# A change to a kernel

A Trainium2 kernel in Tile for eight cores. Each change is traced through the code before it is run; then its result is given, and at the end why.

## The inputs

From the reference program:

~~~python
D_MODEL = 1024
BATCH = 1
SEQ = 512
DEPTH = 2
N_MIXERS = 2
FOURIER_GROUPS = 4
FOURIER_GROUP_DIM = D_MODEL // FOURIER_GROUPS
RET_HEADS = 4
RET_QK_DIM = D_MODEL // RET_HEADS
RET_V_DIM = 2 * RET_QK_DIM
RET_CHUNK = 128
ROPE_BASE = 10000.0
D_FF = -(-8 * D_MODEL // (3 * 256)) * 256
EPS = 1e-6
kernel_name = "hybrid_fourier_retention_adaln_encoder"
_drawn_inputs = setup_float32
def setup_float32(seed: int = 0) -> dict:
    key = jax.random.key(0)
    ks = jax.random.split(key, 14)
    D, F = D_MODEL, D_FF
    n_four = len(range(0, DEPTH, N_MIXERS))
    n_ret = len(range(1, DEPTH, N_MIXERS))
    ret_in_w = 2 * RET_HEADS * RET_QK_DIM + 2 * RET_HEADS * RET_V_DIM
    ret_v_w = RET_HEADS * RET_V_DIM
    nrm = lambda k, shape, s: jax.random.normal(k, shape, jnp.float32) * s
    return {
        "x": nrm(ks[0], (BATCH, SEQ, D), 1.0),
        "c": nrm(ks[1], (BATCH, D), 1.0),
        "w_ada": nrm(ks[2], (DEPTH, D, 6 * D), 0.5 * D ** -0.5),
        "b_ada": nrm(ks[3], (DEPTH, 6 * D), 0.01),
        "norm_mix_g": 1.0 + nrm(ks[4], (DEPTH, D), 0.02),
        "norm_ffn_g": 1.0 + nrm(ks[5], (DEPTH, D), 0.02),
        "w_fourier_out": nrm(ks[6], (n_four, D, D), D ** -0.5),
        "w_ret_in": nrm(ks[7], (n_ret, D, ret_in_w), D ** -0.5),
        "w_ret_out": nrm(ks[8], (n_ret, ret_v_w, D), ret_v_w ** -0.5),
        "w_ffn_in": nrm(ks[9], (DEPTH, D, 2 * F), D ** -0.5),
        "w_ffn_out": nrm(ks[10], (DEPTH, F, D), F ** -0.5),
        "final_norm_g": 1.0 + nrm(ks[11], (D,), 0.02),
        "w_ada_final": nrm(ks[12], (D, 2 * D), 0.5 * D ** -0.5),
        "b_ada_final": nrm(ks[13], (2 * D,), 0.01),
    }
def setup_float32(seed=0):
    import zlib
    import numpy as np
    out = dict(_drawn_inputs(seed))
    spreads = {}
    factors = {'b_ada': 3.445,
     'norm_mix_g': 6.683,
     'norm_ffn_g': 6.915,
     'final_norm_g': 2.977,
     'b_ada_final': 4.284}
    for name, (base, spread) in spreads.items():
        noise = np.random.default_rng([zlib.crc32(name.encode()), seed]).standard_normal(out[name].shape)
        drawn = base * np.exp(spread * noise) if base else spread * noise
        out[name] = __import__('jax').numpy.asarray(drawn.astype(out[name].dtype))
    for name, factor in factors.items():
        out[name] = (out[name] * factor).astype(out[name].dtype)
    return out
def setup_inputs():
    return {k: jnp.asarray(v).astype(jnp.bfloat16) for k, v in setup_float32(0).items()}
~~~

## The kernel

This version passes the check below.

~~~python
from contextlib import ExitStack
import numpy as np
import ml_dtypes
import concourse.bass as bass
from concourse import mybir
from concourse.replica_groups import get_cc_xor_peer_info
BF = mybir.dt.bfloat16
F32 = mybir.dt.float32
I32 = mybir.dt.int32
ACT = mybir.ActivationFunctionType
ALU = mybir.AluOpType
GROUPS = [list(range(8))]
EPS = 1e-6
FT = [(0, 128), (128, 128), (256, 96)]
def input_shard_spec():
    all3 = ("core_a", "core_b", "hbm")
    return {
        "c": (None, all3),
        "x": (None, None, all3),
        "w_fourier_out": (None, ("core_a", "core_b"), None),
        "w_ada": (None, all3, None),
        "w_ada_final": (all3, None),
        "w_ffn_out": (None, all3, None),
        "w_ret_out": (None, ("core_a", "core_b"), None),
    }
def _tables():
    bf = ml_dtypes.bfloat16
    common = np.zeros((128, 128 + 2 * 514))
    common[:, 0:128] = np.eye(128)
    freq = np.concatenate([np.arange(0, 257, 2), np.arange(1, 256, 2)])
    th = 2 * np.pi * ((np.arange(256)[:, None] * freq[None, :]) % 512) / 512
    st = np.concatenate([np.cos(th), np.sin(th)], 1) / np.sqrt(512.0)
    common[:, 128:] = st.reshape(2, 128, 514).transpose(1, 0, 2).reshape(128, 1028)
    common = common.astype(bf)
    n = np.arange(256)
    ang = 2 * np.pi * ((n[:, None] * n[None, :]) % 256) / 256
    dft = np.stack([np.cos(ang), -np.sin(ang)], 0) / 16.0
    dft = dft.reshape(2, 2, 128, 2, 128).transpose(3, 2, 1, 0, 4).reshape(2, 128, 512).astype(bf)
    inv = 10000.0 ** (-np.arange(128) / 128.0)
    lgf = np.log1p(-np.exp2(-5.0 - np.arange(4)))
    lgb = lgf[::-1]
    mask = np.zeros((8, 128, 2, 4, 128))
    rope = np.zeros((8, 128, 2, 2, 128))
    j = np.arange(128)
    toks = lambda e, a: 64 * (j // 16) + 32 * a + 16 * e + j % 16
    for c in range(8):
        h, e = c // 2, c % 2
        for a in range(2):
            q = toks(e, a)
            for st, (sa, se) in enumerate([(0, e), (0, 1 - e), (1, e), (1, 1 - e)]):
                d = q[None, :] - toks(se, sa)[:, None]
                mask[c, :, a, st] = np.exp(np.abs(d) * np.where(d >= 0, lgf[h], lgb[h])) / 16.0
            rope[c, :, a, 0] = np.cos(q[None] * inv[:, None])
            rope[c, :, a, 1] = np.sin(q[None] * inv[:, None])
    rett = np.concatenate([mask.reshape(8, 128, 1024), rope.reshape(8, 128, 512)], 2).astype(bf)
    return common, dft, rett
def kernel(tc, ins, outs):
    nc = tc.nc
    out = outs[0]
    common_np, dft_np, ret_np = _tables()
    common_d = nc.inline_tensor(common_np, name="tab_common")
    dft_d = nc.inline_tensor(dft_np, name="tab_dft")
    ret_d = nc.inline_tensor(ret_np, name="tab_ret")
    with tc.sbuf_pool(name="sb", bufs=1) as sb, tc.sbuf_pool(name="xp", bufs=1) as xp, tc.sbuf_pool(
        name="wk", bufs=2
    ) as wk, tc.psum_pool(name="pm", bufs=5) as pmain, tc.psum_pool(name="pq", bufs=3) as psmall, ExitStack() as stack:
        T = lambda name, shape, dt=BF, tag=None: sb.tile(shape, dt, name=name, tag=tag or name)
        W = lambda name, shape, dt=BF, tag=None: wk.tile(shape, dt, name=name, tag=tag or name)
        PM = lambda shape, dt=F32: pmain.tile(shape, dt, name="psm", tag="m")
        PQ = lambda shape, dt=F32: psmall.tile(shape, dt, name="psq", tag="s")
        mm = nc.tensor.matmul
        V, A = nc.vector, nc.scalar
        def load(dst, src, on=None, eng=None):
            d = (eng or nc.sync).dma_start(out=dst, in_=src)
            if on is not None:
                after(d, on)
            return d
        def after(d, on):
            tc.add_manual_dep(
                d.ins, on.ins.name, mybir.DependencyInfo(mybir.DependencyClass.Sync, mybir.DependencyReason.DATA), reason="load order"
            )
        inflight = []
        def paced(dst, src, on):
            d = load(dst, src, on)
            n = 2 if 3 <= len(inflight) < 10 else 3
            if len(inflight) >= n:
                after(d, inflight[-n])
            inflight.append(d)
        ada = [T(f"ada{l}", [128, 6144]) for l in range(2)]
        ccol = T("ccol", [128, 1])
        A.preload_act_table_set("silu_and_others")
        xg = T("xg", [128, 4, 128])
        load(xg[:], ins["x"][0].rearrange("(a p) d -> p a d", p=128))
        load(ccol[:], ins["c"][0].rearrange("(p o) -> p o", o=1), eng=nc.scalar)
        for o in (0, 1024):
            load(ada[0][:, o : o + 1024], ins["w_ada"][0, :, o : o + 1024])
        vec1 = T("vec1", [64, 128])
        vec2 = T("vec2", [88, 128])
        ident_t = T("ident_t", [128, 128])
        ident = ident_t[:]
        load(vec1[0:48, :], ins["b_ada"][0].rearrange("(a p) -> a p", p=128), eng=nc.scalar)
        load(ident_t[:], common_d[:, 0:128], eng=nc.scalar)
        load(vec1[48:64, :], ins["norm_mix_g"].rearrange("l (a p) -> (l a) p", p=128), eng=nc.gpsimd)
        load(vec2[0:48, :], ins["b_ada"][1].rearrange("(a p) -> a p", p=128), eng=nc.gpsimd)
        load(vec2[48:64, :], ins["norm_ffn_g"].rearrange("l (a p) -> (l a) p", p=128), eng=nc.gpsimd)
        load(vec2[64:80, :], ins["b_ada_final"].rearrange("(a p) -> a p", p=128), eng=nc.gpsimd)
        load(vec2[80:88, :], ins["final_norm_g"].rearrange("(a p) -> a p", p=128), eng=nc.gpsimd)
        wfo = T("wfo", [128, 2, 1024])
        wfo_src = ins["w_fourier_out"][0].rearrange("(a p) d -> p a d", p=128)
        load(wfo[:, :, 0:512], wfo_src[:, :, 0:512])
        pid = nc.sync.partition_id()
        hd = pid // 2
        dft_t = T("dft_t", [128, 2, 2, 128])
        seqt = T("seqt", [128, 2, 514])
        wfi, wfx = [], []
        for l in range(2):
            wfi.append(T(f"wfi{l}", [128, 2, 8, 352], tag=("wfi0", "ada0")[l]))
            wfx.append(T(f"wfx{l}", [128, 3, 1024], tag=f"wfx{l}"))
        wadaf = T("wadaf", [128, 2048], tag="wfx0")
        wq = T("wq", [128, 8, 256])
        wkk = T("wkk", [128, 8, 256])
        wv = T("wv", [128, 8, 512])
        wg = T("wg", [128, 8, 512])
        wro = T("wro", [128, 4, 1024], tag="wfi0")
        rett = T("rett", [128, 1536])
        rsrc = ins["w_ret_in"][0].rearrange("(a p) f -> p a f", p=128)
        wsrc = ins["w_ret_out"][0].rearrange("(a p) d -> p a d", p=128)
        def load_ffn_in(l, t, on=None, k0=0, k1=8, load=load):
            src = ins["w_ffn_in"][l].rearrange("(a p) f -> p a f", p=128)
            load(wfi[l][:, t, k0:k1], src[:, k0:k1, bass.ds(pid * 352 + 2816 * t, 352)], on)
        def load_ffn_out(l, on=None, load=load):
            for m in range(2):
                load(wfx[l][:, m, :], ins["w_ffn_out"][l, 128 * m : 128 * m + 128, :], on)
            load(wfx[l][0:96, 2, :], ins["w_ffn_out"][l, 256:352, :], on)
        def load_wg(k, on):
            load(wg[:, k : k + 4], rsrc[:, k : k + 4, bass.ds(hd * 512 + 4096, 512)], on)
        def loads_after(stage, on):
            if stage == "ss":
                load(dft_t[:].rearrange("p k s i -> p (k s i)"), dft_d[bass.ds(pid % 2, 1)].rearrange("o p f -> (o p) f"), on)
                load(seqt[:], common_d[:, 128:1156].rearrange("p (k f) -> p k f", k=2))
                load(ada[0][:, 2048:3072], ins["w_ada"][0, :, 2048:3072])
                load(wfo[:, :, 512:1024], wfo_src[:, :, 512:1024])
            elif stage == "msa":
                load(ada[0][:, 3072:4096], ins["w_ada"][0, :, 3072:4096], on)
            elif stage == "msb":
                load(ada[0][:, 4096:5120], ins["w_ada"][0, :, 4096:5120], on)
                load_ffn_in(0, 0, on, 0, 4)
            elif stage == "oa":
                load(ada[0][:, 5120:6144], ins["w_ada"][0, :, 5120:6144], on)
            elif stage == "oa2":
                load_ffn_in(0, 0, on, 4, 8)
            elif stage == "ob":
                for k0, k1 in ((0, 2), (2, 5), (5, 8)):
                    load_ffn_in(0, 1, on, k0, k1)
            elif stage == "h0b":
                load_ffn_out(0, on)
                load(ada[1][:, 0:2048], ins["w_ada"][1, :, 0:2048], on)
            elif stage == "h0":
                for k in (0, 4):
                    load(wv[:, k : k + 4], rsrc[:, k : k + 4, bass.ds(hd * 512 + 2048, 512)], on)
            elif stage == "y0a":
                load(wkk[:], rsrc[:, :, bass.ds(hd * 256 + 1024, 256)], on)
                load(wq[:], rsrc[:, :, bass.ds(hd * 256, 256)], on)
                load_wg(0, on)
            elif stage == "hra":
                load(rett[:], ret_d[bass.ds(pid, 1)].rearrange("o p f -> (o p) f"), on)
            elif stage == "y0b":
                load_wg(4, on)
                for o in range(2048, 5120, 1024):
                    paced(ada[1][:, o : o + 1024], ins["w_ada"][1, :, o : o + 1024], on)
            elif stage == "hr":
                for k in range(4):
                    paced(wro[:, k], wsrc[:, k], on)
            elif stage == "kv":
                for k in (0, 4):
                    load_ffn_in(1, 0, on, k, k + 4, paced)
                paced(ada[1][:, 5120:6144], ins["w_ada"][1, :, 5120:6144], on)
                for o in (0, 1024):
                    paced(wadaf[:, o : o + 1024], ins["w_ada_final"][:, o : o + 1024], on)
                for k in (0, 4):
                    load_ffn_in(1, 1, on, k, k + 4, paced)
            elif stage == "rrb":
                load_ffn_out(1, on)
        warm_t = T("warm_t", [128, 512])
        V.memset(warm_t[:], 0.0)
        ones = T("ones", [128, 128])
        V.memset(ones[:], 1.0 / 1024.0)
        ones2 = T("ones2", [128, 128])
        V.memset(ones2[:], 1.0 / 512.0)
        epsc = T("epsc", [128, 1], F32)
        V.memset(epsc[:], EPS)
        X = lambda name, shape, dt=BF: xp.tile(shape, dt, name=name)
        ssx = X("ssx", [128, 8, 4], F32)
        xx = X("xx", [128, 8, 64])
        mra = [X("mra0", [128, 8, 2], F32), X("mra1", [128, 8, 16], F32)]
        mrg = [X(f"mrg{i}", [128, 8, 8], F32) for i in range(2)]
        mrs = X("mrs", [128, 8, 16], F32)
        mrb1 = X("mrb1", [128, 8, 24], F32)
        mrc1 = X("mrc1", [128, 8, 24], F32)
        hx = {n: [[X(f"{n}{a}{h}", [128, 8, 4, 32]) for h in range(2)] for a in range(2)] for n in ("h0_", "hr_", "hf_")}
        yx = {n: [[X(f"{n}{a}{h}", [128, 8, 128]) for h in range(2)] for a in range(2)] for n in ("ym_", "y0_", "y1_")}
        for n, a in (("ym_", 0), ("y1_", 1)):
            yx[n][a][1:] = [X(f"{n}{a}{h}", [128, 8, 64]) for h in (1, 2)]
        rr = [[X(f"rr{a}{h}", [128, 8, 64]) for h in range(2)] for a in range(2)]
        kp = [X(f"kp{a}", [128, 256]) for a in range(2)]
        vp = [X(f"vp{a}", [128, 512]) for a in range(2)]
        fx = [X(f"fin{a}", [128, 8, 256]) for a in range(2)]
        pairs = sum(hx.values(), []) + sum(yx.values(), []) + rr
        dsts = [ssx, xx] + mra + mrg + [mrs, mrb1, mrc1] + sum(pairs, []) + kp + vp + fx
        shared = [["h0_10", "h0_11"], ["hf_10", "hf_11"], ["fin0", "fin0b"], ["kp0", "vp0", "vp1", "kp1"]]
        names = [d.name for d in dsts] + [f.name + "b" for f in fx]
        group_of = {n: g for g in shared for n in g}
        first_of = {n: group_of[n][0] if n in group_of else n for n in names}
        firsts = sorted(set(first_of.values()), key=names.index)
        cc = stack.enter_context(tc.collective(replica_groups=GROUPS, shared_outs=[d[:] for d in dsts], sems=len(firsts)))
        sem_of = {n: cc.sems[firsts.index(first_of[n])] for n in names}
        sent = {}
        def arrives(key, inc, view):
            g = group_of.get(key, [key])
            sent[key] = (inc, view)
            if key == g[-1]:
                cc.wait_inc(sem_of[key], sum(sent[n][0] for n in g), acquire=[sent[n][1] for n in g])
        def exchange(dst, src, **pat):
            view, key = dst if isinstance(dst, tuple) else (dst[:], dst.name)
            arrives(key, cc.remote_dma_broadcast_einops(view, src[:], remote_sem=sem_of[key], **pat), view)
        def gather(dst, src):
            exchange(dst, src, repeat="R p f -> S p R f")
        def alltoall(dst, src):
            exchange(dst, src, rearrange="R P S F -> S P R F")
        def to_peer(dst, src):
            sem = sem_of[dst.name]
            for arm in tc.SwitchCoreId([mybir.EngineType.Pool], n=512):
                p = get_cc_xor_peer_info(arm.logical, 1, node_id_4=arm.node_id_4)
                cc.remote_dma(
                    dst[:], src[:], remote_sem=sem, pid=p.peer_pid, routing_id=p.peer_routing_id, dma_engine_mask=p.peer_dma_mask
                )
            arrives(dst.name, 16, dst[:])
        stack.enter_context(
            tc.manual_schedule(engines={mybir.EngineType.PE, mybir.EngineType.Activation, mybir.EngineType.DVE})
        )
        voff = (nc.vector.partition_id() % 2) * 16
        def warm(n):
            p = PM([128, 256])
            for _ in range(n):
                mm(p[:], lhsT=warm_t[:, 0:128], rhs=warm_t[:, 0:256], start=True, stop=True)
        def table_log():
            A.preload_act_table_set("natural_log_exp_and_others")
        def table_silu():
            A.preload_act_table_set("silu_and_others")
        def rsqrt(x, v, scale=1.0):
            A.activation(out=x[:], in_=v[:], func=ACT.Ln, scale=scale, bias=epsc[:, 0:1])
            A.activation(out=x[:], in_=x[:], func=ACT.Exp, scale=-0.5)
        warm(18)
        csil = T("csil", [128, 1])
        def partial_mods(n, parts):
            pr = PQ([128, n])
            cols = [w[:, o : o + 128] for w in parts for o in range(0, w.shape[1], 128)]
            for m, w in enumerate(cols):
                mm(pr[:, m : m + 1], lhsT=w, rhs=csil[:], start=True, stop=True)
            return pr
        def mods(recv, parts, bias):
            n = recv.shape[2]
            s = T("s_" + recv.name, [128, n], F32)
            i = V.tensor_add(out=s[:], in0=partial_mods(n, parts)[:], in1=bias)
            gather(recv, s)
            return i
        def mod_sum(dst, recv):
            return V.tensor_reduce(out=dst, in_=recv.rearrange("p r m -> p m r"), axis=mybir.AxisListType.X, op=ALU.add)
        ss = T("ss", [128, 4], F32)
        for t in range(4):
            if t < 2:
                junk = W("junk", [128, 128], tag="t1")
                A.activation(out=junk[:], in_=xg[:, t, :], func=ACT.Square, accum_out=ss[:, t : t + 1])
            else:
                junk = W("junkv", [128, 128], tag="sq")
                last = V.scalar_tensor_tensor(
                    out=junk[:], in0=xg[:, t, :], scalar=1.0, in1=xg[:, t, :], op0=ALU.mult, op1=ALU.mult, accum_out=ss[:, t : t + 1]
                )
        gather(ssx, ss)
        loads_after("ss", last)
        A.activation(out=csil[:], in_=ccol[:], func=ACT.Silu)
        table_log()
        pvec = PM([128, 64], BF)
        nc.tensor.transpose(pvec[:], vec1[:], ident[0:64, 0:64])
        pm0 = partial_mods(16, [ada[0][:, 0:2048]])
        px = PM([128, 512], BF)
        for t in range(4):
            nc.tensor.transpose(px[:, 128 * t : 128 * t + 128], xg[:, t, :], ident)
        xsend = T("xsend", [128, 8, 64])
        r = T("r", [128, 4], F32)
        mod_sum(r[:], ssx[:])
        negr = T("negr", [128, 4], F32)
        rsqrt(r, r, 1.0 / 1024.0)
        vt = T("vt", [128, 152], F32)
        vb = T("vb", [128, 152], F32)
        vt1, vt2 = vt[:, 0:128], vt[:, 128:152]
        def vectors(o, p):
            cols = slice(o, o + p.shape[1])
            V.tensor_copy(out=vt[:, cols], in_=p[:])
            V.tensor_scalar(out=vb[:, cols], in0=vt[:, cols], scalar1=0.125, scalar2=None, op0=ALU.mult)
        vectors(0, pvec)
        vbg = T("vbg", [128, 8], F32)
        V.scalar_tensor_tensor(out=vbg[:], in0=vb[:, 8:16], scalar=0.125, in1=vt1[:, 48:56], op0=ALU.add, op1=ALU.mult)
        s0 = T("s0", [128, 8, 2], F32)
        t0 = T("t0", [128, 8], F32)
        V.tensor_tensor(out=t0[:], in0=pm0[:, 8:16], in1=vt1[:, 48:56], op=ALU.mult)
        V.tensor_add(out=s0[:, :, 0], in0=pm0[:, 0:8], in1=vb[:, 0:8])
        last = V.tensor_add(out=s0[:, :, 1], in0=t0[:], in1=vbg[:])
        alltoall(mra[0], s0)
        loads_after("msa", last)
        V.tensor_scalar(out=negr[:], in0=r[:], scalar1=-1.0, scalar2=None, op0=ALU.mult)
        xs = T("xs", [128, 6, 128])
        for i, k in enumerate([0, 1, 2, 3, 2, 3]):
            f = (r if i < 4 else negr)[:, k : k + 1]
            if i in (0, 1, 2):
                A.activation(out=xs[:, i, :], in_=xg[:, k, :], func=ACT.Copy, scale=f)
            else:
                V.tensor_scalar(out=xs[:, i, :], in0=xg[:, k, :], scalar1=f, scalar2=None, op0=ALU.mult)
        fold = T("fold", [128, 2, 1024])
        def fold_mm(s, o):
            p = PM([128, 512])
            for k in range(2):
                mm(p[:], lhsT=dft_t[:, k, s, :], rhs=wfo[:, k, 512 * o : 512 * o + 512], start=(k == 0), stop=(k == 1))
            return fold[:, s, 512 * o : 512 * o + 512], p[:]
        for s in range(2):
            dst, src = fold_mm(s, 0)
            A.copy(out=dst, in_=src)
        A.copy(out=xsend[:].rearrange("p s t -> p (s t)"), in_=px[:])
        alltoall(xx, xsend)
        mod0 = T("mod0", [128, 48], F32)
        mod1 = T("mod1", [128, 48], F32)
        modf = T("modf", [128, 16], F32)
        def gs_of(name, sc, ng):
            g = T(name, [128, 8], F32)
            V.scalar_tensor_tensor(out=g[:], in0=sc, scalar=1.0, in1=ng, op0=ALU.add, op1=ALU.mult)
            return g
        ps = []
        for s in range(2):
            p = PM([128, 258])
            for par, (o, n) in enumerate([(0, 129), (129, 128)]):
                for k in range(4):
                    mm(
                        p[:, o : o + n], lhsT=xs[:, k + 2 * par * (k // 2), :], rhs=seqt[:, k % 2, 257 * s + o : 257 * s + o + n],
                        start=(k == 0), stop=(k == 3),
                    )
            ps.append(p)
            if s == 0:
                pm0 = partial_mods(8, [ada[0][:, 2048:3072]])
        shg = T("shg", [128, 4], F32)
        mod_sum(shg[:, 0:2], mra[0][:])
        V.tensor_scalar(out=shg[:, 2:3], in0=shg[:, 1:2], scalar1=-1.0, scalar2=None, op0=ALU.mult)
        sg0 = T("s_mrg0", [128, 8], F32)
        loads_after("msb", V.tensor_add(out=sg0[:], in0=pm0[:], in1=vb[:, 16:24]))
        gather(mrg[0], sg0)
        pvec = PQ([128, 88], BF)
        nc.tensor.transpose(pvec[:], vec2[:], ident[0:88, 0:88])
        folds = [fold_mm(s, 1) for s in range(2)]
        gm = T("gm", [128, 2, 512])
        part = lambda v, a: v.rearrange("p b (r a i) -> p b r a i", r=4, a=2)[:, :, :, a, :]
        direct = lambda s, a: part(ps[s][:, 0:258].rearrange("p (b i) -> p b i", b=2)[:, :, 0:128], a)
        mirror = lambda s, a: part(ps[s][:, 1:257].rearrange("p (b i) -> p b i", b=2)[:, :, ::-1], a)
        lower = lambda s, a: part(gm[:, s, 0:256].rearrange("p (i b) -> p b i", b=2), a)
        upper = lambda s, a: part(gm[:, s, 256:512].rearrange("p (i b) -> p b i", b=2), a)
        for a in range(2):
            V.tensor_scalar(out=lower(0, a), in0=direct(0, a), scalar1=shg[:, 1:2], scalar2=None, op0=ALU.mult)
            if a == 0:
                A.activation(out=lower(1, a), in_=direct(1, a), func=ACT.Copy, scale=shg[:, 1:2])
                V.scalar_tensor_tensor(
                    out=gm[:, 0, 0:1], in0=shg[:, 0:1], scalar=512.0**0.5, in1=gm[:, 0, 0:1], op0=ALU.mult, op1=ALU.add
                )
            V.tensor_scalar(out=upper(0, a), in0=mirror(0, a), scalar1=shg[:, 1:2], scalar2=None, op0=ALU.mult)
            if a == 0:
                A.activation(out=upper(1, a), in_=mirror(1, a), func=ACT.Copy, scale=shg[:, 2:3])
                for dst, src in folds:
                    A.copy(out=dst, in_=src)
            else:
                V.tensor_scalar(out=lower(1, a), in0=direct(1, a), scalar1=shg[:, 1:2], scalar2=None, op0=ALU.mult)
                V.tensor_scalar(out=upper(1, a), in0=mirror(1, a), scalar1=shg[:, 2:3], scalar2=None, op0=ALU.mult)
        mod_sum(mod0[:, 16:24], mrg[0][:])
        vectors(64, pvec)
        vbb = T("vbb", [128, 48], F32)
        identf = T("identf", [128, 128], F32)
        gmt = gm[:].rearrange("p s (r a t) -> p s r a t", r=8, a=2)
        def fourier_out(a, c0=0, c1=8):
            ends = (3, 5, 7) if a == 0 else (3, 7)
            for c in range(c0, c1):
                p = PM([128, 8, 32])
                for s in range(2):
                    mm(p[:], lhsT=fold[:, s, 128 * c : 128 * c + 128], rhs=gmt[:, s, :, a, :], start=(s == 0), stop=(s == 1))
                if c == 0 or c - 1 in ends:
                    c0, n = c, min(e for e in ends if e >= c) + 1 - c
                    ysend = W(f"ysend{n}", [128, 8, n, 32], tag="ysend" if n == 4 else "ysend2")
                if c % 2 == 0:
                    i = V.tensor_scalar(out=ysend[:, :, c - c0, :], in0=p[:], scalar1=mod0[:, 16 + c : 17 + c], scalar2=None, op0=ALU.mult)
                else:
                    i = A.activation(out=ysend[:, :, c - c0, :], in_=p[:], func=ACT.Copy, scale=mod0[:, 16 + c : 17 + c])
                if c in ends:
                    alltoall(yx["ym_"][a][ends.index(c)], ysend[:].rearrange("p s c t -> p s (c t)"))
            return i
        loads_after("oa", fourier_out(0))
        mods(mrs, [ada[0][:, 3072:5120]], vb[:, 24:40])
        loads_after("oa2", fourier_out(1, 0, 4))
        xr = [T("xr0", [128, 8, 32], F32), T("xr1", [128, 8, 32], F32)]
        bc = lambda v, n=8: v.unsqueeze(2).to_broadcast([128, n, 32])
        PC = [slice(0, 4), slice(4, 8)]
        class Norm:
            def __init__(self, a, gs, sh, name):
                self.a, self.gs, self.sh, self.name = a, gs, sh, name
                self.src = self.sq = self.t1 = None
            def begin(self, first=None):
                self.p = [PQ([128, 4, 32]) for _ in range(2)]
                self.src = self.p
                if first is not None:
                    for h in range(2):
                        mm(self.p[h][:], lhsT=ident, rhs=first[:, PC[h], 32 * self.a : 32 * self.a + 32], start=True, stop=False)
                    return
                flat = lambda t: t.rearrange("p c t -> p (c t)")
                for h in range(2):
                    mm(flat(self.p[h][:]), lhsT=identf[:], rhs=flat(xr[self.a][:, PC[h], :]), start=True, stop=False)
            def reduce(self, slots, h):
                p = PQ([128, 4, 32]) if self.src is None else self.p[h]
                parts = slots(p[:], h)
                for i, (dst, s) in enumerate(parts):
                    mm(dst, lhsT=ident, rhs=s, start=(i == 0 and self.src is None), stop=(i == len(parts) - 1))
                if self.src is None:
                    V.tensor_add(out=xr[self.a][:, PC[h], :], in0=p[:], in1=xr[self.a][:, PC[h], :])
            def piece(self, h):
                return xr[self.a][:, PC[h], :] if self.src is None else self.p[h][:]
            def reduce_dve(self, recv, h, first=None):
                t = W("ysum", [128, 128], F32, tag="t1")
                if recv[h].shape[2] == 64:
                    for e in range(2):
                        V.tensor_reduce(
                            out=t[:].rearrange("p (c e t) -> p e c t", c=4, e=2)[:, e], axis=mybir.AxisListType.X, op=ALU.add,
                            in_=recv[h][:].rearrange("p (i e) (c t) -> p e c t i", e=2, c=4)[:, e],
                        )
                else:
                    V.tensor_reduce(out=t[:], in_=recv[h][:].rearrange("p r f -> p f r"), axis=mybir.AxisListType.X, op=ALU.add)
                v = xr[self.a][:, PC[h], :]
                return V.tensor_add(out=v, in0=t[:].rearrange("p (c t) -> p c t", c=4), in1=v if first is None else first)
            def square(self, h):
                if self.sq is None:
                    self.sq = W("sq", [128, 11, 32])
                return A.activation(out=self.sq[:, PC[h], :], in_=self.piece(h), func=ACT.Square)
            def scale(self, h):
                if self.t1 is None:
                    self.t1 = W("t1", [128, 8, 32], F32)
                return V.tensor_tensor(out=self.t1[:, PC[h], :], in0=self.piece(h), in1=bc(self.gs[:, PC[h]], 4), op=ALU.mult)
            def mean(self, h):
                if h == 0:
                    self.pn = PQ([128, 32])
                for c in range(4 * h, 4 * h + 4):
                    mm(self.pn[:], lhsT=ones[:], rhs=self.sq[:, c, :], start=(c == 0), stop=(c == 7))
            def rstd(self):
                self.r = W("rstd", [128, 32], F32)
                rsqrt(self.r, self.pn)
            def keep(self):
                for h in range(2):
                    A.copy(out=xr[self.a][:, PC[h], :], in_=self.p[h][:])
            def times_r(self, h, src):
                n = src.shape[1] if h is None else 4
                sl = slice(0, 8) if h is None else PC[h]
                V.tensor_tensor(out=self.t1[:, sl, :], in0=src[:, sl, :], in1=self.r[:].unsqueeze(1).to_broadcast([128, n, 32]), op=ALU.mult)
            def send(self, dst, halves=(0, 1)):
                if 0 in halves:
                    self.h = W(self.name, [128, 8, 32])
                for h in halves:
                    self.times_r(h, self.t1)
                    i = V.tensor_tensor(out=self.h[:, PC[h], :], in0=self.t1[:, PC[h], :], in1=bc(self.sh[:, PC[h]], 4), op=ALU.add)
                    d = dst[h]
                    gather((d[:].rearrange("p r c t -> p r (c t)"), d.name), self.h[:, PC[h], :].rearrange("p c t -> p (c t)"))
                return i
            def square_out(self, h):
                self.square(h)
                if h == 0:
                    return A.activation(out=self.sq[:, 8:11, :], in_=self.piece(0)[:, 0:3, :], func=ACT.Square)
            def scale_out(self, h):
                if h == 0:
                    self.tb = W("fin", [128, 8, 32])
                V.tensor_tensor(
                    out=self.tb[:].rearrange("p (j q) t -> p q j t", j=2)[:, 2 * h : 2 * h + 2],
                    in0=self.piece(h).rearrange("p (q j) t -> p q j t", j=2),
                    in1=self.gs[:, PC[h]].rearrange("p (q j) -> p q j", j=2).unsqueeze(3).to_broadcast([128, 2, 2, 32]), op=ALU.mult,
                )
            def mean_out(self):
                pn = PQ([128, 1])
                for i in range(8):
                    mm(pn[:], lhsT=self.sq[:, i : i + 4, :].rearrange("p c t -> p (c t)"), rhs=ones[:, 0:1], start=(i == 0), stop=(i == 7))
                self.r = W("rout", [128, 1], F32)
                rsqrt(self.r, pn)
            def rows(self):
                self.pt = PQ([128, 2, 128], BF)
                for j in range(2):
                    nc.tensor.transpose(self.pt[:, j, :], self.tb[:, 4 * j : 4 * j + 4, :].rearrange("p q t -> p (q t)"), ident)
            def send_out(self):
                fsend = W("fsend", [128, 256])
                for h in range(2):
                    part = slice(64 * h, 64 * h + 64)
                    V.scalar_tensor_tensor(
                        out=fsend[part], in0=self.pt[part].rearrange("p j f -> p (j f)"), scalar=self.r[part, 0:1],
                        in1=shrows[part], op0=ALU.mult, op1=ALU.add,
                    )
                    gather((fx[self.a][part], fx[self.a].name + "b" * h), fsend[part])
        def slots_y(recv):
            def slots(p, h):
                if h == 0 or len(recv) == 2:
                    return [(p.rearrange("p c t -> p (c t)"), recv[h][:, r, :]) for r in range(8)]
                return [(p[:, 2 * i - 2 : 2 * i, :].rearrange("p c t -> p (c t)"), recv[i][:, r, :]) for i in (1, 2) for r in range(8)]
            return slots
        def slots_r(recv):
            return lambda p, h: [(p[:, :, 16 * e : 16 * e + 16], recv[h][:, 2 * i + e, :]) for e in range(2) for i in range(4)]
        gs_ffn0 = T("gs_ffn0", [128, 8], F32)
        nh0 = [Norm(a, gs_ffn0[:], mod0[:, 24:32], "hsend") for a in range(2)]
        n = nh0[0]
        n.begin(xx)
        ym = slots_y(yx["ym_"][0])
        for h in range(2):
            n.reduce(ym, h)
            n.square(h)
            if h == 0:
                mod_sum(mod0[:, 24:40], mrs[:])
                V.scalar_tensor_tensor(
                    out=gs_ffn0[:], in0=mod0[:, 32:40], scalar=1.0, in1=vt1[:, 112:120], op0=ALU.add, op1=ALU.mult
                )
            n.scale(h)
        for h in range(2):
            n.mean(h)
        n.rstd()
        n.send(hx["h0_"][0])
        n.keep()
        loads_after("ob", fourier_out(1, 4, 8))
        mods(mrg[1], [ada[0][:, 5120:6144]], vb[:, 40:48])
        warm(10)
        table_silu()
        def norm_b_sum(h):
            i = nh0[1].reduce_dve(yx["ym_"][1], h, xx[:, PC[h], 32:64])
            nh0[1].square(h)
            nh0[1].scale(h)
            return i
        def norm_b_rstd():
            for h in range(2):
                nh0[1].mean(h)
            nh0[1].rstd()
            table_silu()
        def late_vectors():
            mod_sum(mod0[:, 40:48], mrg[1][:])
            A.copy(out=identf[:], in_=ident)
            V.tensor_copy(out=vbb[:, 0:32], in_=vb[:, 80:112])
            V.tensor_copy(out=vbb[:, 32:48], in_=vb[:, 128:144])
        def ffn_half(l, a, hh, gate, evac, hooks):
            hook = lambda key: [f() for f in hooks.get(key, [])]
            act = W("act", [128, 3, 256])
            sg = W("sg", [128, 3, 256])
            tiles = {}
            def tile_in(t, m, halves):
                o, n = FT[m]
                if (t, m) not in tiles:
                    tiles[t, m] = PM([128, 256])
                p = tiles[t, m]
                for k in range(8):
                    if k // 4 in halves:
                        mm(p[0:n, :], lhsT=wfi[l][:, t, k, o : o + n], rhs=hh[k // 4][:, :, k % 4, :], start=(k == 0), stop=(k == 7))
                return p[0:n, :]
            if a == 0:
                for m in range(3):
                    tile_in(0, m, (0,))
            hook("H")
            for m, (o, n) in enumerate(FT):
                A.activation(out=sg[0:n, m, :], in_=tile_in(0, m, (1,) if a == 0 else (0, 1)), func=ACT.Silu)
                hook(f"G{m}")
            for m, (o, n) in enumerate(FT):
                V.tensor_tensor(out=act[0:n, m, :], in0=tile_in(1, m, (0, 1)), in1=sg[0:n, m, :], op=ALU.mult)
                hook(f"U{m}")
            pos = {}
            def tile_out(c, ms):
                if c not in pos:
                    pos[c] = PM([128, 256])
                for m in ms:
                    n = FT[m][1]
                    mm(pos[c][:], lhsT=wfx[l][0:n, m, 128 * c : 128 * c + 128], rhs=act[0:n, m, :], start=(m == 0), stop=(m == 2))
            halved = l == 1 and a == 1
            ends = (3, 5, 7) if halved else (3, 7)
            for c in range(3):
                tile_out(c, (0, 1))
            for c in range(8):
                if halved and c == 7:
                    for i in range(2):
                        p = PM([128, 128])
                        cols = slice(128 * i, 128 * i + 128)
                        for m in range(3):
                            n = FT[m][1]
                            mm(p[:], lhsT=wfx[l][0:n, m, 896:1024], rhs=act[0:n, m, cols], start=(m == 0), stop=(m == 2))
                        dst, src = ysend[:, 4 * i : 4 * i + 4, 1, :], p[:].rearrange("p (s t) -> p s t", s=4)
                        if i == 0:
                            last = A.activation(out=dst, in_=src, func=ACT.Copy, scale=gate[:, 7:8])
                        else:
                            last = V.tensor_scalar(out=dst, in0=src, scalar1=gate[:, 7:8], scalar2=None, op0=ALU.mult)
                    alltoall(yx["y1_"][1][2], ysend[:].rearrange("p s c t -> p s (c t)"))
                    continue
                tile_out(c, (2,) if c < 3 else (0, 1, 2))
                if c == 0 or c - 1 in ends:
                    c0, nc_ = c, min(e for e in ends if e >= c) + 1 - c
                    ysend = W(f"ysend{nc_}", [128, 8, nc_, 32], tag="ysend" if nc_ == 4 else "ysend2")
                src = pos[c][:].rearrange("p (s t) -> p s t", s=8)
                if evac[c] == "V":
                    last = V.tensor_scalar(out=ysend[:, :, c - c0, :], in0=src, scalar1=gate[:, c : c + 1], scalar2=None, op0=ALU.mult)
                else:
                    last = A.activation(out=ysend[:, :, c - c0, :], in_=src, func=ACT.Copy, scale=gate[:, c : c + 1])
                hook(f"O{c}")
                if c in ends:
                    alltoall(yx[("y0_", "y1_")[l]][a][ends.index(c)], ysend[:].rearrange("p s c t -> p s (c t)"))
            return last
        nr = [Norm(a, None, mod1[:, 0:8], "hsend") for a in range(2)]
        h0 = hx["h0_"]
        both = lambda f: [lambda: f(0), lambda: f(1)]
        hooks = {
            "H": [lambda: loads_after("h0b", norm_b_sum(0))],
            "G2": [lambda: norm_b_sum(1), table_log],
            "U0": [norm_b_rstd],
            "U2": [lambda: loads_after("h0", nh0[1].send(hx["h0_"][1])), late_vectors],
            "O6": [lambda: mods(mra[1], [ada[1][:, 0:2048]], vb[:, 64:80])],
        }
        last = ffn_half(0, 0, h0[0], mod0[:, 40:48], "VAVAVAVA", hooks)
        loads_after("y0a", last)
        def mix1():
            mod_sum(mod1[:, 0:16], mra[1][:])
            g = gs_of("gs_mix1", mod1[:, 8:16], vt1[:, 56:64])
            for n in nr:
                n.gs = g[:]
        hr = hx["hr_"]
        hq = [T(f"hq{a}", [128, 8, 128], tag=("hq0", "gm")[a]) for a in range(2)]
        def own_tokens(a):
            for h in range(2):
                V.tensor_copy(
                    out=hq[a][:, PC[h], :].rearrange("p c (r t) -> p c r t", r=8),
                    in_=hr[a][h][:, :, :, bass.ds(voff, 16)].rearrange("p r c t -> p c r t"),
                )
        y0a, y0b = yx["y0_"]
        hooks = {
            "G0": [lambda: nr[0].reduce_dve(y0a, 0)],
            "G1": [lambda: nr[0].reduce_dve(y0a, 1), mix1],
            "G2": [table_log, *both(nr[0].square), *both(nr[0].scale)],
            "U1": [*both(nr[0].mean), nr[0].rstd, lambda: nr[0].send(hr[0], (0,))],
            "U2": [lambda: loads_after("hra", nr[0].send(hr[0], (1,)))],
            "O4": [lambda: own_tokens(0)],
        }
        loads_after("y0b", ffn_half(0, 1, h0[1], mod0[:, 40:48], "VAVAVAVA", hooks))
        ko = [T(f"ko{a}", [128, 256]) for a in range(2)]
        qT = [T(f"qT{a}", [128, 2, 128]) for a in range(2)]
        vo = [T(f"vo{a}", [128, 512]) for a in range(2)]
        sgT = [T(f"sgT{a}", [128, 4, 128]) for a in range(2)]
        mask = rett[:, 0:1024].rearrange("p (a j t) -> p a j t", a=2, j=4)
        rope = rett[:, 1024:1536].rearrange("p (a s t) -> p a s t", a=2, s=2)
        def proj(a, w, fs=(0, 1), p=None):
            p = p or PM([128, 2, 128])
            for f in fs:
                for k in range(8):
                    mm(p[:, f, :], lhsT=w[:, k, 128 * f : 128 * f + 128], rhs=hq[a][:, k, :], start=(k == 0), stop=(k == 7))
            return p
        def rotate(a, p, dst):
            t1 = W("rt1", [128, 2, 128])
            t2 = W("rt2", [128, 2, 128])
            V.tensor_tensor(out=t1[:], in0=p[:], in1=rope[:, a, 0, :].unsqueeze(1).to_broadcast([128, 2, 128]), op=ALU.mult)
            V.tensor_tensor(out=t2[:], in0=p[:], in1=rope[:, a, 1, :].unsqueeze(1).to_broadcast([128, 2, 128]), op=ALU.mult)
            V.tensor_sub(out=dst[:, 0, :], in0=t1[:, 0, :], in1=t2[:, 1, :])
            return V.tensor_add(out=dst[:, 1, :], in0=t2[:, 0, :], in1=t1[:, 1, :])
        def rotate_k(a, p):
            i = rotate(a, p, ko[a][:].rearrange("p (f t) -> p f t", f=2))
            to_peer(kp[a], ko[a])
            return i
        pv = [None, None]
        def proj_v(a, k0, k1):
            if k0 == 0:
                pv[a] = PM([128, 512])
            for k in range(k0, k1):
                mm(pv[a][:], lhsT=hq[a][:, k, :], rhs=wv[:, k, :], start=(k == 0), stop=(k == 7))
        def store_v(a):
            junk = W("junkv", [128, 512], tag="rsend")
            nmean = W("nmean", [128, 2], F32)
            A.activation(out=junk[:], in_=pv[a][:], func=ACT.Copy, accum_out=nmean[:, 0:1])
            A.activation(out=nmean[:, 1:2], in_=nmean[:, 0:1], func=ACT.Copy, scale=-1.0 / 512.0)
            A.activation(out=vo[a][:], in_=pv[a][:], func=ACT.Identity, bias=nmean[:, 1:2])
            to_peer(vp[a], vo[a])
        def proj_g(a, d0, d1):
            p = PM([128, d1 - d0, 128])
            for d in range(d0, d1):
                for k in range(8):
                    mm(p[:, d - d0, :], lhsT=wg[:, k, 128 * d : 128 * d + 128], rhs=hq[a][:, k, :], start=(k == 0), stop=(k == 7))
            A.activation(out=sgT[a][:, d0:d1, :], in_=p[:], func=ACT.Silu)
        ksrc = [ko[0], kp[0], ko[1], kp[1]]
        vsrc = [vo[0], vp[0], vo[1], vp[1]]
        sc = [T(f"sc{a}", [128, 4, 128]) for a in range(2)]
        z = [T(f"z{a}", [128, 4, 128]) for a in range(2)]
        ysq = [T(f"ysq{a}", [128, 4, 128]) for a in range(2)]
        gr = [T(f"gr{a}", [128, 128], F32) for a in range(2)]
        def scores(a):
            p = PM([128, 4, 128])
            for st in range(4):
                for f in range(2):
                    mm(p[:, st, :], lhsT=ksrc[st][:, 128 * f : 128 * f + 128], rhs=qT[a][:, f, :], start=(f == 0), stop=(f == 1))
            V.tensor_tensor(out=sc[a][:], in0=p[:], in1=mask[:, a], op=ALU.mult)
        def attend(a, e):
            p = PM([128, 2, 128])
            for j in range(2):
                d = 2 * e + j
                for st in range(4):
                    mm(p[:, j, :], lhsT=vsrc[st][:, 128 * d : 128 * d + 128], rhs=sc[a][:, st, :], start=(st == 0), stop=(st == 3))
            return p
        def gated(a, e, p):
            if a * e == 1:
                V.tensor_tensor(out=z[a][:, 2 * e : 2 * e + 2, :], in0=p[:], in1=sgT[a][:, 2 * e : 2 * e + 2, :], op=ALU.mult)
            A.activation(out=ysq[a][:, 2 * e : 2 * e + 2, :], in_=p[:], func=ACT.Square)
            if a * e == 0:
                V.tensor_tensor(out=z[a][:, 2 * e : 2 * e + 2, :], in0=p[:], in1=sgT[a][:, 2 * e : 2 * e + 2, :], op=ALU.mult)
        def group_var(a):
            pvar = PQ([128, 128])
            for d in range(4):
                mm(pvar[:], lhsT=ones2[:], rhs=ysq[a][:, d, :], start=(d == 0), stop=(d == 3))
            rsqrt(gr[a], pvar)
        def ret_out(a, between):
            po = {}
            def tile_mm(c, ds=range(4)):
                if c not in po:
                    po[c] = PM([128, 2, 128])
                for j in range(2):
                    for d in ds:
                        o = 128 * (c + j)
                        mm(po[c][:, j, :], lhsT=wro[:, d, o : o + 128], rhs=z[a][:, d, :], start=(j == 0 and d == 0), stop=(j == 1 and d == 3))
            for c in range(0, 8, 2):
                if c > 2:
                    tile_mm(c)
                if c == 0:
                    for ds in ((0, 1), (2, 3)):
                        tile_mm(0, ds)
                        tile_mm(2, ds)
                    between()
                if c % 4 == 0:
                    rsend = W("rsend", [128, 8, 4, 16])
                for j in range(2):
                    i = V.scalar_tensor_tensor(
                        out=rsend[:, :, c % 4 + j, :], in0=po[c][:, j, :].rearrange("p (s t) -> p s t", s=8), scalar=mod1[:, 16 + c + j : 17 + c + j],
                        in1=gr[a][:].rearrange("p (s t) -> p s t", s=8), op0=ALU.mult, op1=ALU.mult,
                    )
                if c % 4 == 2:
                    alltoall(rr[a][c // 4], rsend[:].rearrange("p s c t -> p s (c t)"))
            return i
        pk = proj(0, wkk)
        pq = proj(0, wq)
        nr[1].reduce_dve(y0b, 0)
        nr[1].square(0)
        nr[1].reduce(slots_y(y0b), 1)
        nr[1].square(1)
        nr[1].scale(0)
        nr[1].scale(1)
        rotate_k(0, pk)
        proj_v(0, 0, 6)
        for h in range(2):
            nr[1].mean(h)
        proj_v(0, 6, 8)
        nr[1].rstd()
        loads_after("hr", nr[1].send(hr[1]))
        rotate(0, pq, qT[0])
        table_silu()
        store_v(0)
        proj_g(0, 0, 4)
        mods(mrb1, [ada[1][:, 2048:5120]], vbb[:, 0:24])
        own_tokens(1)
        proj_v(1, 0, 8)
        store_v(1)
        loads_after("kv", rotate_k(1, proj(1, wkk)))
        rotate(1, proj(1, wq), qT[1])
        proj_g(1, 0, 4)
        table_log()
        scores(0)
        mod_sum(mod1[:, 16:40], mrb1[:])
        nf = [Norm(a, None, mod1[:, 24:32], "hsend") for a in range(2)]
        nf[0].begin()
        for e in range(2):
            gated(0, e, attend(0, e))
        group_var(0)
        ret_out(0, lambda: None)
        gs_ffn1 = gs_of("gs_ffn1", mod1[:, 32:40], vt1[:, 120:128])
        for n in nf:
            n.gs = gs_ffn1[:]
        scores(1)
        mods(mrc1, [ada[1][:, 5120:6144], wadaf[:]], vbb[:, 24:48])
        gated(1, 0, attend(1, 0))
        r0 = slots_r(rr[0])
        for h in range(2):
            nf[0].reduce(r0, h)
            nf[0].square(h)
            nf[0].scale(h)
        p = attend(1, 1)
        for h in range(2):
            nf[0].mean(h)
        nf[0].rstd()
        gated(1, 1, p)
        mod_sum(mod1[:, 40:48], mrc1[:, :, 0:8])
        nf[0].send(hx["hf_"][0])
        shb = T("shb", [128, 2, 2, 4, 32])
        rest = T("sh_rest", [128, 8], F32)
        spread = lambda v: v.rearrange("p (q j) -> p j q", j=2).unsqueeze(3).to_broadcast([128, 2, 4, 32])
        shrows = T("shrows", [128, 256], F32)
        gs_fin = T("gs_fin", [128, 8], F32)
        def last_mods():
            mod_sum(modf[:], mrc1[:, :, 8:24])
            V.scalar_tensor_tensor(out=gs_fin[:], in0=modf[:, 8:16], scalar=1.0, in1=vt2[:, 16:24], op0=ALU.add, op1=ALU.mult)
            V.tensor_copy(out=shb[:, 0], in_=spread(modf[:, 0:8]))
            V.tensor_sub(out=rest[:].rearrange("p (q j) -> p j q", j=2), in0=modf[:, 0:8].rearrange("p (q j) -> p j q", j=2), in1=shb[:, 0, :, :, 0])
            V.tensor_copy(out=shb[:, 1], in_=spread(rest[:]))
        def between():
            group_var(1)
            nf[0].keep()
            table_silu()
        loads_after("rrb", ret_out(1, between))
        last_mods()
        def shift_rows():
            ps = PQ([128, 2, 128])
            for j in range(2):
                for i in range(2):
                    mm(ps[:, j, :], lhsT=shb[:, i, j].rearrange("p q t -> p (q t)"), rhs=ident, start=(i == 0), stop=(i == 1))
            A.copy(out=shrows[:], in_=ps[:].rearrange("p j f -> p (j f)"))
        fin = [Norm(a, gs_fin[:], modf[:, 0:8], "fin") for a in range(2)]
        hf = hx["hf_"]
        hooks = {
            "G2": [*both(lambda h: nf[1].reduce_dve(rr[1], h)), *both(nf[1].square), table_log, *both(nf[1].scale)],
            "U1": [*both(nf[1].mean), nf[1].rstd, table_silu],
            "U2": [lambda: nf[1].send(hf[1])],
        }
        ffn_half(1, 0, hf[0], mod1[:, 40:48], "VAVAVAVA", hooks)
        dst_rows = out[0].rearrange("(r a t) (q f) -> a q t r f", r=8, a=2, t=32, q=4)
        def store_rows(a, h):
            for q in (2 * h, 2 * h + 1):
                eng = nc.sync if a == 0 or q % 2 == 0 else nc.scalar
                load(dst_rows[a, q], fx[a][32 * q : 32 * q + 32, :, :], last if a == 0 else None, eng)
        hooks = {
            "G0": [shift_rows],
            "G2": [table_log, *both(lambda h: fin[0].reduce_dve(yx["y1_"][0], h))],
            "U0": [*both(fin[0].square_out), *both(fin[0].scale_out)],
            "U1": [fin[0].rows, fin[0].mean_out],
            "U2": [fin[0].send_out],
        }
        last = ffn_half(1, 1, hf[1], mod1[:, 40:48], "AAAAAVAV", hooks)
        fin[1].begin()
        warm(3)
        y1b = slots_y(yx["y1_"][1])
        for h in range(2):
            fin[1].reduce(y1b, h)
            fin[1].square_out(h)
            fin[1].scale_out(h)
        fin[1].mean_out()
        fin[1].rows()
        fin[1].send_out()
        for a in range(2):
            for h in range(2):
                store_rows(a, h)
~~~

## The check

Each version is built for the chip and then run in the instruction-level simulator with its race detector on. The run must end, and the outputs must be finite and agree with the reference within bounds. A version can fail by a data race, a semaphore race, a deadlock, NaN or inf, wrong values, a read of memory that it has not written, or a refusal by the build. The simulator fills memory that was never written with NaN and refuses most reads of bytes that still belong to an earlier tile. Tile gives a tile its slot at its first write; tiles of one tag take their slots in the order in which the code first writes them, while other ready work may be reordered; a deadlock over slots is found when the kernel is built. The race detector takes semaphore waits and drains, with what follows from them, as order. Queue order serves between TensorE's matmuls and transposes, except in the row-tile case below; on another engine it does not order a compute instruction's write after an earlier compute instruction's read, whatever the distance. It also counts as data races, when nothing orders them, two engines on one PSUM bank and 32-partition quadrant, reads included; two matmuls from different row tiles of one tiling mode into one bank and quadrant; and two Pool instructions in which different Q7 cores both read or both write the same 16 partitions, the cores being counted from each operand's start partition. A wait on an engine's compute instruction covers its earlier compute instructions. Most reads of SBUF or PSUM bytes last written under another tensor's name are refused, padding included.

## Change 1, to the kernel above

~~~diff
--- before.py
+++ after.py
@@ -82,7 +82,7 @@
         inflight = []
         def paced(dst, src, on):
             d = load(dst, src, on)
-            n = 2 if 3 <= len(inflight) < 10 else 3
+            n = 2 if 3 <= len(inflight) < 11 else 3
             if len(inflight) >= n:
                 after(d, inflight[-n])
             inflight.append(d)
@@ -123,6 +123,7 @@
         wg = T("wg", [128, 8, 512])
         wro = T("wro", [128, 4, 1024], tag="wfi0")
         rett = T("rett", [128, 1536])
+        rett_src = ret_d[bass.ds(pid, 1)].rearrange("o p f -> (o p) f")
         rsrc = ins["w_ret_in"][0].rearrange("(a p) f -> p a f", p=128)
         wsrc = ins["w_ret_out"][0].rearrange("(a p) d -> p a d", p=128)
         def load_ffn_in(l, t, on=None, k0=0, k1=8, load=load):
@@ -133,7 +134,7 @@
                 load(wfx[l][:, m, :], ins["w_ffn_out"][l, 128 * m : 128 * m + 128, :], on)
             load(wfx[l][0:96, 2, :], ins["w_ffn_out"][l, 256:352, :], on)
         def load_wg(k, on):
-            load(wg[:, k : k + 4], rsrc[:, k : k + 4, bass.ds(hd * 512 + 4096, 512)], on)
+            load(wg[:, k : k + 2], rsrc[:, k : k + 2, bass.ds(hd * 512 + 4096, 512)], on)
         def loads_after(stage, on):
             if stage == "ss":
                 load(dft_t[:].rearrange("p k s i -> p (k s i)"), dft_d[bass.ds(pid % 2, 1)].rearrange("o p f -> (o p) f"), on)
@@ -149,26 +150,29 @@
                 load(ada[0][:, 5120:6144], ins["w_ada"][0, :, 5120:6144], on)
             elif stage == "oa2":
                 load_ffn_in(0, 0, on, 4, 8)
+                load_ffn_in(0, 1, on, 0, 2)
             elif stage == "ob":
-                for k0, k1 in ((0, 2), (2, 5), (5, 8)):
+                for k0, k1 in ((2, 5), (5, 8)):
                     load_ffn_in(0, 1, on, k0, k1)
             elif stage == "h0b":
                 load_ffn_out(0, on)
                 load(ada[1][:, 0:2048], ins["w_ada"][1, :, 0:2048], on)
             elif stage == "h0":
+                load(wkk[:], rsrc[:, :, bass.ds(hd * 256 + 1024, 256)], on)
+            elif stage == "y0a":
+                load(wq[:], rsrc[:, :, bass.ds(hd * 256, 256)], on)
                 for k in (0, 4):
                     load(wv[:, k : k + 4], rsrc[:, k : k + 4, bass.ds(hd * 512 + 2048, 512)], on)
-            elif stage == "y0a":
-                load(wkk[:], rsrc[:, :, bass.ds(hd * 256 + 1024, 256)], on)
-                load(wq[:], rsrc[:, :, bass.ds(hd * 256, 256)], on)
+            elif stage == "hra":
+                load(rett[:, 1024:1536], rett_src[:, 1024:1536], on)
                 load_wg(0, on)
-            elif stage == "hra":
-                load(rett[:], ret_d[bass.ds(pid, 1)].rearrange("o p f -> (o p) f"), on)
             elif stage == "y0b":
-                load_wg(4, on)
+                for k in (2, 4, 6):
+                    load_wg(k, on)
                 for o in range(2048, 5120, 1024):
                     paced(ada[1][:, o : o + 1024], ins["w_ada"][1, :, o : o + 1024], on)
             elif stage == "hr":
+                paced(rett[:, 0:1024], rett_src[:, 0:1024], on)
                 for k in range(4):
                     paced(wro[:, k], wsrc[:, k], on)
             elif stage == "kv":
@@ -543,7 +547,6 @@
             nh0[1].rstd()
             table_silu()
         def late_vectors():
-            mod_sum(mod0[:, 40:48], mrg[1][:])
             A.copy(out=identf[:], in_=ident)
             V.tensor_copy(out=vbb[:, 0:32], in_=vb[:, 80:112])
             V.tensor_copy(out=vbb[:, 32:48], in_=vb[:, 128:144])
@@ -616,8 +619,10 @@
         hooks = {
             "H": [lambda: loads_after("h0b", norm_b_sum(0))],
             "G2": [lambda: norm_b_sum(1), table_log],
-            "U0": [norm_b_rstd],
-            "U2": [lambda: loads_after("h0", nh0[1].send(hx["h0_"][1])), late_vectors],
+            "U0": [norm_b_rstd, lambda: mod_sum(mod0[:, 40:48], mrg[1][:])],
+            "U1": [lambda: nh0[1].send(hx["h0_"][1], (0,))],
+            "U2": [lambda: loads_after("h0", nh0[1].send(hx["h0_"][1], (1,)))],
+            "O4": [late_vectors],
             "O6": [lambda: mods(mra[1], [ada[1][:, 0:2048]], vb[:, 64:80])],
         }
         last = ffn_half(0, 0, h0[0], mod0[:, 40:48], "VAVAVAVA", hooks)
~~~

### Trace

1. The hunks in order.
- `paced`: the two-deep window becomes `3 <= len(inflight) < 11`.
- `rett_src`: a new DRAM view of this core's table row, 128 by 1536.
- `load_wg`: writes `wg[:, k : k + 2]` instead of four k-blocks.
- `oa2`/`ob`: the load of `wfi[0][:, 1, 0:2]` moves from `ob` to `oa2`.
- `h0`/`y0a`: `wkk` moves to `h0`; `wv` moves to `y0a`, after `wq`.
- `hra`: loads `rett[:, 1024:1536]`, then `load_wg(0)`. `y0b` calls `load_wg` with 2, 4, 6. `hr` begins with a paced load of `rett[:, 0:1024]`.
- `late_vectors` loses the `mod_sum` of `mrg[1]`. The first `ffn_half`'s hooks now do that sum at U0, send h0_10 at U1, send h0_11 at U2 and run `late_vectors` at O4.

2. Pacing by count. `y0b` adds entries 0, 1, 2 with n = 3 and no edge, as the length is at most 2. At `hr`, the mask has length 3, so n = 2 and it waits on entry 1. The four `wro` loads are entries 4 to 7, each waiting on the entry two back (entry 7 on entry 5). At `kv`, two `wfi1` loads are entries 8 and 9; `ada[1][:, 5120:6144]` sees length 10, so n = 2 and it waits on 8. The `wadaf` loads are 11 and 12 with n = 3, waiting on 8 and 9; the last two are 13 and 14, waiting on 10 and 11. Every edge points to an earlier DMA. The new bound 11 shifts the old one by exactly the added entry.

3. Could a paced wait meet a slot wait in a cycle? `wro` has tag `wfi0` and needs the last reads of `wfi[0]`, which are U-stage matmuls of `ffn_half(0, 1, ...)`, issued before `hr`. `wfi[1]` needs `ada[0]` free; its last reader is `mods(mrg[1], [ada[0][:, 5120:6144]], ...)`, before the first `ffn_half`. `wadaf` needs `wfx[0]`, last read in `ffn_half(0, 1, ...)`. None of those readers depends on a paced entry. The mask load ahead of `wro` needs only the `hr` instruction and entry 1, a load of `ada[1]` from `y0b`. Program order is a valid order for all of them.

4. Is `rett_src` a legal source? `ret_d` is 8 by 128 by 1536 in DRAM. `bass.ds(pid, 1)` selects one row, "(o p) f" merges a size-1 dimension, and the column slices keep a unit last step: 512 elements are 1024 bytes per partition, 1024 are 2048. Destination shapes are 128 by 512 and 128 by 1024. `pid` belongs to `nc.sync`, and both loads take the default `nc.sync`. The whole-row form of the same view was already loaded there.

5. Who writes each part of `rett` before it is read? `rope = rett[:, 1024:1536]` is first read by `rotate_k(0, pk)`, which precedes `loads_after("hr", ...)`. Its bytes come from `hra`, traced at U2 of the second `ffn_half`, so they precede it. `mask = rett[:, 0:1024]` is first read by `scores(0)`, after both `hr` and `kv`; the paced mask load precedes it and Tile generates its wait. The halves are disjoint columns, 0 to 1023 and 1024 to 1535, so the mask write cannot touch bytes `rotate` reads. Even a whole-tile dependency would put the mask load after `rotate_k(0, pk)` and before `rotate(0, pq, ...)`, which it does not need: delay, no cycle.

6. Coverage of `wg`: calls with 0, 2, 4, 6 write k = 0-1, 2-3, 4-5, 6-7. `proj_g(0, 0, 4)` reads k = 0 to 7 after `y0b`. No block is left unwritten.

7. `wfi[0][:, 1]`: `oa2` writes k = 0-1, `ob` writes 2-4 and 5-7. The first read is `tile_in(1, 0, (0, 1))` in the first `ffn_half`, after `ob`. `wfi0` got its slot at `msb`. `on` at `oa2` is the `i` returned by `fourier_out(1, 0, 4)`, a real instruction.

8. `wkk` at `h0` (U2 of the first half), `wq` and `wv` at `y0a`: each has its own tag, and the readers `proj(0, wkk)`, `proj(0, wq)` and `proj_v` all come after the second `ffn_half`. No earlier owner exists for those bytes.

9. `mod0[:, 40:48]` is written by the `mod_sum` at U0. Its first reader is the `gate` scalar in the c = 0 evacuation, after U2, so the write comes first. `mrg[1]` was gathered with its `wait_inc` registered in `mods(mrg[1], ...)`, before this `ffn_half`. Can the earlier DVE wait stall cores on each other? Each core's send of `mrg[1]` depends on its own partial mods and not on h0_10, so every core reaches it.

10. The split send. U1 calls `send(..., (0,))`: 0 is in `halves`, so `self.h` takes an `hsend` slot; `times_r(0, ...)` scales `t1[:, 0:4]`, and h0_10 goes out. U2 reuses `self.h` and `t1[:, 4:8]`. The `self.r` they read was made by `norm_b_rstd` at U0. Does anything reuse `t1` or `hsend` in between? U1 and U2 contain only the `act` products, and `act` has its own tag. The broadcast reads columns of half 0 while DVE writes half 1, disjoint bytes.

11. Does the shared semaphore break? h0_10 and h0_11 share one. `arrives("h0_10", ...)` only records, since the last name is h0_11; the second call issues `wait_inc` for the sum, acquiring both views. No partial value is waited for, so increments landing in either order meet the same full count. Readers of both views are in `ffn_half(0, 1, ...)`, later.

12. `loads_after("h0", ...)` receives the U2 send's returned `i`, which is set for halves (1,).

13. `late_vectors` at O4: `identf` is first used by `nf[0].begin()`; `vbb` first by `mods(mrb1, ...)`. Both follow the second `ffn_half`. `vb[:, 80:112]` and `vb[:, 128:144]` were complete after `vectors(64, pvec)`. O6 reads `vb`, not `vbb`. The operands are SBUF on ScalarE and VectorE, and a copy is in every table set, as the Trainium skill's ScalarE page states of cheap functions.

14. PSUM: no hunk adds a PM or PQ tile, and SBUF gains no tile. `norm_b_rstd` still takes one PQ tile at the same place.

15. Weighing. No fault was found. The riskiest access is the mask half of `rett`, loaded late through the paced queue; `loads_after("hr", ...)` standing before `scores(0)` closes it. What stays open is the builder's handling of a column slice on the `pid`-indexed view, which the printed lines support. The forecast is that the version passes.

Verdict before the run: it passes the check (chance of passing: 89 in 100).

### Result

The version passed the check.

## Why change 1 passed

A near version read memory that it had not written, or went out of bounds:

~~~text
concourse.bass_interp.WorkerFailure: Worker process crashed during simulation: 1 (exit code 1), 3 (exit code 1), 4 (exit code 1), 5 (exit code 1), 6 (exit code 1), 7 (exit code 1), 8 (exit code 1)
Worker 1 raised RuntimeError: Attempt to read data for sbuf tensor mod0_308 (id: 92) accessed memory that's uninitialized
(The other workers' errors are in this exception's `raised`, and on stderr.)
~~~

From that version to this one:

~~~diff
--- before.py
+++ after.py
@@ -548,5 +548,4 @@
             table_silu()
         def late_vectors():
-            mod_sum(mod0[:, 40:48], mrg[1][:])
             A.copy(out=identf[:], in_=ident)
             V.tensor_copy(out=vbb[:, 0:32], in_=vb[:, 80:112])
@@ -621,5 +620,5 @@
             "H": [lambda: loads_after("h0b", norm_b_sum(0))],
             "G2": [lambda: norm_b_sum(1), table_log],
-            "U0": [norm_b_rstd],
+            "U0": [norm_b_rstd, lambda: mod_sum(mod0[:, 40:48], mrg[1][:])],
             "U1": [lambda: nh0[1].send(hx["h0_"][1], (0,))],
             "U2": [lambda: loads_after("h0", nh0[1].send(hx["h0_"][1], (1,)))],
~~~

The version was most easily broken at the FFN gate. In the first `ffn_half`, `gate` is `mod0[:, 40:48]`, and every evacuation uses `gate[:, c : c + 1]` as its scale, from c = 0, which follows the U2 hooks. This change moves `late_vectors` from U2 to O4, and `hook(f"O{c}")` runs only after the evacuation of c. Had the sum of `mrg[1]` stayed in `late_vectors`, the evacuations of c = 0 to 4 would have come before the only write of those eight columns.

The line that keeps it right is `"U0": [norm_b_rstd, lambda: mod_sum(mod0[:, 40:48], mrg[1][:])]`, three hook points before the first evacuation. The near version differs in just that: the sum sits in `late_vectors`. Its message reports a read of `mod0_308` that is uninitialized. The message names neither instruction nor columns; the c = 0 evacuation on VectorE is likely.

The deciding rule comes from the message: for most reads in the simulator, bytes must be written before they are read. By itself Tile draws no dependency from a read to a write that the code issues after the read.

What stays at O4 is harmless there: `identf` is first read by `nf[0].begin()` and `vbb` by `mods(mrb1, ...)`, both after the second `ffn_half`. The near fault on a chip is not run.

The trace in hindsight. The forecast was right. Step 9 decided it: it puts the `mod_sum` at U0 and the first reader of `mod0[:, 40:48]` at the c = 0 evacuation, which is the order the near version breaks. Step 13 completes it by checking what remains at O4. Recounted: mask entry 3 waits on 1, `wro` entries 4 to 7 on 2 to 5, entry 10 on 8, entries 13 and 14 on 10 and 11; `wg` blocks 0-7 are covered. Step 15 picked the mask half of `rett` as riskiest, while the near run failed at the gate columns; its reason for the mask still holds. The pass settles step 15's doubt on the column slice of the `pid`-indexed view.

To carry over. When a helper that bundles several writes is moved to a later hook, list each write's first reader separately. A modulation sum that feeds the evacuation scale must stay ahead of the first evacuation, even if the other writes can move.
